# A change to a kernel

A Trainium2 kernel in raw Bass for eight cores. Each change is traced through the code before it is run; then its result is given, and at the end why.

## The inputs

From the reference program:

~~~python
D_MODEL = 1024
BATCH = 4
SEQ = 8192
DEPTH = 1
GRID_W = 64
CTX_LEN = 256
HEAD_DIM = 64
N_HEADS_DIFF = 8
N_HEADS_NA = 8
DIFF_QK_WIDTH = N_HEADS_DIFF * 2 * HEAD_DIM
DIFF_V_WIDTH = N_HEADS_DIFF * 2 * HEAD_DIM
NA_WIDTH = N_HEADS_NA * HEAD_DIM
IN_WIDTH = 2 * DIFF_QK_WIDTH + DIFF_V_WIDTH + 3 * NA_WIDTH + 2 * D_MODEL
NA_KH = 8
NA_KW = 16
Q_BLOCK = 128
ROPE_BASE = 10000.0
N_GROUPS = 4
EXPERTS_PER_GROUP = 8
N_EXPERTS = N_GROUPS * EXPERTS_PER_GROUP
TOP_K_IN_GROUP = 2
EXPERT_HIDDEN = 512
NORM_EPS = 1e-6
kernel_name = "hybrid_diffattn_natten_hmoe_block"
def setup_inputs(seed: int = 0) -> dict:
    key = jax.random.key(seed)
    ks = jax.random.split(key, 32)
    f32 = jnp.float32
    L, D = DEPTH, D_MODEL
    def nrm(k, shape, scale):
        return jax.random.normal(k, shape, f32) * scale
    def gain(k, shape):
        return 1.0 + 0.02 * jax.random.normal(k, shape, f32)
    return {
        "x": nrm(ks[0], (BATCH, SEQ, D), 1.0),
        "c": nrm(ks[1], (BATCH, D), 1.0),
        "ctx": nrm(ks[2], (BATCH, CTX_LEN, D), 1.0),
        "c_ctx": nrm(ks[3], (D,), 1.0),
        "w_ada": nrm(ks[4], (L, D, 6 * D), 0.5 * D ** -0.5),
        "b_ada": nrm(ks[5], (L, 6 * D), 0.02),
        "norm1_w": gain(ks[6], (L, D)),
        "norm2_w": gain(ks[7], (L, D)),
        "w_in": nrm(ks[8], (L, D, IN_WIDTH), D ** -0.5),
        "q_norm_a": gain(ks[9], (L, HEAD_DIM)),
        "k_norm_a": gain(ks[10], (L, HEAD_DIM)),
        "lambda_q1": nrm(ks[11], (L, HEAD_DIM), 0.1),
        "lambda_k1": nrm(ks[12], (L, HEAD_DIM), 0.1),
        "lambda_q2": nrm(ks[13], (L, HEAD_DIM), 0.1),
        "lambda_k2": nrm(ks[14], (L, HEAD_DIM), 0.1),
        "subln_a": gain(ks[15], (L, 2 * HEAD_DIM)),
        "q_norm_b": gain(ks[16], (L, HEAD_DIM)),
        "k_norm_b": gain(ks[17], (L, HEAD_DIM)),
        "na_rel_bias": nrm(ks[18], (L, N_HEADS_NA, 2 * NA_KH - 1, 2 * NA_KW - 1), 0.1),
        "w_branch_a": nrm(ks[19], (L, DIFF_V_WIDTH, D), DIFF_V_WIDTH ** -0.5),
        "w_branch_b": nrm(ks[20], (L, NA_WIDTH, D), NA_WIDTH ** -0.5),
        "w_out": nrm(ks[21], (L, D, D), D ** -0.5),
        "w_router_group": nrm(ks[22], (L, D, N_GROUPS), D ** -0.5),
        "b_router_group": nrm(ks[23], (L, N_GROUPS), 0.01),
        "w_router_expert": nrm(ks[24], (L, N_GROUPS, D, EXPERTS_PER_GROUP), D ** -0.5),
        "b_router_expert": nrm(ks[25], (L, N_GROUPS, EXPERTS_PER_GROUP), 0.01),
        "w_expert_gate": nrm(ks[26], (L, N_EXPERTS, D, EXPERT_HIDDEN), D ** -0.5),
        "w_expert_up": nrm(ks[27], (L, N_EXPERTS, D, EXPERT_HIDDEN), D ** -0.5),
        "w_expert_down": nrm(ks[28], (L, N_EXPERTS, EXPERT_HIDDEN, D), EXPERT_HIDDEN ** -0.5),
    }
~~~

## The kernel

This version passes the check below. Parts that the changes do not touch are left out, as marked.

~~~python
import contextlib
import numpy as np
import concourse.bass as bass
import concourse.mybir as mybir
from concourse.bass_utils import run_bass_kernel_spmd
F32 = mybir.dt.float32
BF16 = mybir.dt.bfloat16
I32 = mybir.dt.int32
AF = mybir.ActivationFunctionType
ALU = mybir.AluOpType
AX = mybir.AxisListType
D = 1024
# ... lines 13 to 22 left out
class Buf:
    __slots__ = ("name", "lw", "rd")
    def __init__(self, name=""):
        self.name = name
        self.lw = None
        self.rd = []
class Prog:
# ... lines 30 to 39 left out
        self.waited = {e: {} for e in self.ENGS}
# ... lines 41 to 43 left out
    def _mksem(self, name):
        self.nsem += 1
        return self.stack.enter_context(self.nc.semaphore(f"{name}_{self.nsem}"))
# ... lines 47 to 49 left out
    def init_dma_pool(self, n, n_sw=8):
        for _ in range(n):
            self.dma_pool.append([self._mksem("dma"), 0])
        self.sw_pool = [[self._mksem("swdma"), 0] for _ in range(n_sw)]
# ... lines 54 to 62 left out
    def _wait(self, eng, h):
        if h is None:
            return
        sem, val, _ = h
# ... lines 67 to 92 left out
    def op(self, eng, fn, reads=(), writes=(), extra=(), inc=True):
        self._deps(eng, reads, writes, extra)
        self.ninstr += 1
        if not inc:
            self.q[eng].append(lambda e, fn=fn: fn(e))
            return None
        if self.cnt[eng] >= SEM_LIMIT:
            self._newsem(eng)
        self.cnt[eng] += 1
        sem = self.cur[eng]
        h = (sem, self.cnt[eng], eng)
        self.q[eng].append(lambda e, fn=fn, sem=sem: fn(e).then_inc(sem, 1))
        self._commit(h, reads, writes)
        return h
    def dma(self, eng, out, in_, reads=(), writes=(), extra=(), **kw):
        self._deps(eng, reads, writes, extra)
        slot = self._dma_slot(eng)
        if slot[1] > 0:
            self._wait(eng, (slot[0], slot[1], "dma"))
        if slot[1] >= SEM_LIMIT * 16:
            slot[0] = self._mksem("dma")
            slot[1] = 0
        sem = slot[0]
        slot[1] += 16
        h = (sem, slot[1], "dma")
        self.q[eng].append(lambda e, out=out, in_=in_, sem=sem, kw=kw:
                           e.dma_start(out=out, in_=in_, **kw).then_inc(sem, 16))
        self.ninstr += 1
        self._commit(h, reads, writes)
        return h
    def idma(self, fn, reads=(), writes=(), eng="pool"):
# ... lines 124 to 128 left out
            slot[0] = self._mksem("dma")
# ... lines 130 to 132 left out
        h = (sem, slot[1], "dma")
# ... lines 134 to 141 left out
    def flush(self):
        self.wait_all_dma("sync")
        with self.nc.Block() as block:
            m = {"sync": block.sync, "act": block.scalar, "pool": block.gpsimd,
                 "pe": block.tensor, "dve": block.vector}
            for e in self.ENGS:
                fns = self.q[e]
                if not fns:
                    continue
                def body(engine, fns=fns):
                    for f in fns:
                        f(engine)
                m[e](body)
        self.q = {e: [] for e in self.ENGS}
class Ctx:
    pass
def build(debug=(), upto=99, opts=None):
    opts = opts or {}
    nc = bass.Bass("TRN2", target_bir_lowering=False)
    K = Ctx()
    K.nc = nc
    def din(name, shape, dt=F32):
        return nc.dram_tensor(name, list(shape), dt, kind="ExternalInput").ap()
    def dscr(name, shape, dt):
        kind = "ExternalOutput" if name in debug else "Internal"
        return nc.dram_tensor(name, list(shape), dt, kind=kind).ap()
    I = {}
# ... lines 169 to 174 left out
    I["b_ada"] = din("b_ada", [1, 6 * D])
    I["norm1_w"] = din("norm1_w", [1, D])
    I["norm2_w"] = din("norm2_w", [1, D])
    I["w_in"] = din("w_in", [D, INW])
    for n in ("q_norm_a", "k_norm_a", "lambda_q1", "lambda_k1", "lambda_q2", "lambda_k2", "q_norm_b", "k_norm_b"):
        I[n] = din(n, [1, 64])
    I["subln_a"] = din("subln_a", [1, 128])
    I["nabias"] = din("nabias", [2, 8, 8, 128, 512])
    I["w_branch_a"] = din("w_branch_a", [D, D])
    I["w_branch_b"] = din("w_branch_b", [512, D])
    I["w_out"] = din("w_out", [D, D])
# ... lines 186 to 191 left out
    S = {}
    S["M"] = dscr("M", [2, 6 * D], F32)
    S["QTA"] = dscr("QTA", [8, 128, NOWN], BF16)
    S["KTA"] = dscr("KTA", [8, 128, NKA], BF16)
    S["VA"] = dscr("VA", [NKA, 1024], BF16)
    S["QTB"] = dscr("QTB", [4, 128, NOWN], BF16)
# ... lines 198 to 203 stand in the diff
    S["HX2"] = dscr("HX2", [NOWN, D], BF16)
    S["Y"] = dscr("Y", [NSLOT * 128, D], F32)
    S["WG16"] = dscr("WG16", [32 * 128, 8 * 512], BF16)
    S["WU16"] = dscr("WU16", [32 * 128, 8 * 512], BF16)
    S["WD16"] = dscr("WD16", [32 * 128, 4 * D], BF16)
    K.I, K.S, K.out = I, S, out
    with contextlib.ExitStack() as gst:
        P = Prog(nc, gst)
        P.init_dma_pool(12)
        K.P = P
        K.ident = gst.enter_context(nc.sbuf_tensor("ident", [128, 128], F32))
        K.identb = gst.enter_context(nc.sbuf_tensor("identb", [128, 128], BF16))
        K.b_ident = Buf("ident")
        K.b_identb = Buf("identb")
# ... lines 218 to 220 left out
             reads=[K.b_ident], writes=[K.b_ident])
        P.op("pool", lambda e: e.tensor_copy(K.identb[:], K.ident[:]), reads=[K.b_ident], writes=[K.b_identb])
        K.ccT = gst.enter_context(nc.sbuf_tensor("ccT", [128, 8, 2], F32))
        K.b_ccT = Buf("ccT")
        phase1(K)
# ... lines 226 to 234 stand in the diff
def load_bcast(K, P, tile, dram_row, buf):
    return P.dma("sync", tile, dram_row.partition_broadcast(128), writes=[buf])
def phase1(K):
    nc, P, I, S = K.nc, K.P, K.I, K.S
    with contextlib.ExitStack() as st:
        sb = lambda n, s, d: st.enter_context(nc.sbuf_tensor(n, s, d))
        ps = lambda n, s, d: st.enter_context(nc.psum_tensor(n, s, d))
        NCH = 9
        NXT = 3
        Wb = sb("p1_W", [128, 8, NCH * 512], BF16)
        b_W = [[Buf() for _ in range(8)] for _ in range(NCH)]
        winv = I["w_in"].rearrange("(kc p) n -> p kc n", p=128)
        def load_w(c):
            for kc in range(8):
                P.dma("pool", Wb[:, kc, c * 512:(c + 1) * 512], winv[:, kc, c * 512:(c + 1) * 512], writes=[b_W[c][kc]])
        xT = [sb(f"p1_xT{i}", [128, 8, 256], F32) for i in range(NXT)]
        b_xT = [Buf() for _ in range(NXT)]
# ... lines 252 to 254 left out
        b_xt = [Buf() for _ in range(3)]
# ... lines 256 to 259 left out
        b_rc, b_rs = [Buf() for _ in range(3)], [Buf() for _ in range(3)]
# ... lines 261 to 271 left out
        b_sq = [Buf() for _ in range(3)]
# ... lines 273 to 279 left out
        b_ra, b_rb, b_na, b_tn, b_ss8, b_r8 = [[Buf() for _ in range(NU)] for _ in range(6)]
        vg = [sb(f"p1_vg{i}", [128, 512], BF16) for i in range(6)]
        b_vg = [Buf() for _ in range(6)]
# ... lines 283 to 289 left out
        NPC = 5
        pc = [ps(f"p1_pc{i}", [128, 512], F32) for i in range(NPC)]
        b_pc = [Buf() for _ in range(NPC)]
        pRB = ps("p1_pRB", [128, 512], F32)
        b_pRB = Buf()
        pTb = [ps(f"p1_pTb{i}", [128, 8, 128], BF16) for i in range(2)]
        b_pTb = [Buf(), Buf()]
        cnt = {"pc": 0, "pTb": 0, "sq": 0, "vg": 0, "u": 0}
        groups = [(18 + j, "B") for j in range(14)] + [(32, "C")] + [(16, "B1"), (17, "B1")] + [(j, "A") for j in range(16)]
        NG = len(groups)
        chunks_of = {"B": [2, 3, 4, 5], "B1": [2, 3, 7, 4, 5, 8], "C": [2, 3, 7, 4, 5, 8], "A": [2, 3, 7, 4, 5, 8, 0, 1, 6]}
# ... lines 301 to 327 left out
        for h in range(2):
            P.dma("sync", bad[h], I["b_ada"][:, h * D:(h + 1) * D].partition_broadcast(2), writes=[b_bad[h]])
# ... lines 330 to 343 left out
        wav = I["w_ada"].rearrange("(kc p) n -> p kc n", p=128)
# ... lines 345 to 353 left out
        for kc in range(8):
# ... lines 355 to 357 left out
        for c in range(8):
            pi = c % NPC
# ... lines 360 to 422 left out
        def chunk(i, c):
# ... lines 424 to 427 left out
            pi = cnt["pc"] % NPC
# ... lines 429 to 470 left out
        def fin1(i, u):
            k = units[(i, u)]
            n = 16 if groups[i // 2][1] == "B" else 24
            P.op("dve", lambda e: e.tensor_scalar(out=ss8[k][:, 0:n], in0=ss8[k][:, 0:n], scalar1=1.0 / 64, scalar2=EPS,
                                                  op0=ALU.mult, op1=ALU.add), reads=[b_ss8[k]], writes=[b_ss8[k]])
            P.op("pool", lambda e: e.tensor_tensor(out=r8[k][:, 0:n], in0=ss8[k][:, 0:n], in1=nhalf[:, 0:n], op=ALU.pow),
                 reads=[b_ss8[k], b_c], writes=[b_r8[k]])
        def fin2(i, u):
            k = units[(i, u)]
            n = 16 if groups[i // 2][1] == "B" else 24
            t3 = tn[k][:].rearrange("p (a b) -> p a b", b=64)
            P.op("dve", lambda e: e.tensor_tensor(out=ra[k][:], in0=ra[k][:], in1=rb[k][:], op=ALU.add), reads=[b_ra[k], b_rb[k]], writes=[b_ra[k]])
# ... lines 483 to 487 left out
        def fin3(i, u):
# ... lines 489 to 492 left out
            for (nt, off, stg, b_stg) in ([(8, 0, stA[u][d], b_stA[u][d])] + ([] if kind == "B" else [(4, 8, stB[u][d], b_stB[u][d])])):
                qi = cnt["pTb"] % 2
                cnt["pTb"] += 1
                for jj in range(nt):
                    P.op("pe", lambda e, jj=jj, off=off, qi=qi: e.transpose(pTb[qi][:, jj, :], tn[k][:, (off + jj) * 128:(off + jj + 1) * 128], K.identb[:]),
                         reads=[b_tn[k], K.b_identb], writes=[b_pTb[qi]], inc=(jj == nt - 1))
                P.op("act", lambda e, nt=nt, qi=qi, stg=stg: e.copy(out=stg[:, :, t * 128:(t + 1) * 128], in_=pTb[qi][:, 0:nt, :]),
                     reads=[b_pTb[qi]], writes=[b_stg])
            if t == 1:
# ... lines 502 to 504 left out
                if kind != "B":
# ... lines 506 to 521 left out
        for g in range(NG):
# ... lines 523 to 526 left out
            for t in range(2):
                i = 2 * g + t
                for x, c in enumerate(ch):
# ... lines 530 to 536 left out
                    lastk = 3 if kind == "B" else 7
# ... lines 538 to 547 left out
def phase2(K, heads=range(8), qblocks=range(8), precast=True):
    nc, P, I, S = K.nc, K.P, K.I, K.S
    NKT = NKA // 128
    with contextlib.ExitStack() as st:
        sb = lambda n, s, d: st.enter_context(nc.sbuf_tensor(n, s, d))
        ps = lambda n, s, d: st.enter_context(nc.psum_tensor(n, s, d))
# ... lines 554 to 556 left out
        b_KT, b_QT, b_V = [Buf(), Buf()], [Buf(), Buf()], [Buf(), Buf()]
        for i in range(2):
            P.op("pool", lambda e, i=i: e.memset(V[i][:, :, 128:130], 1.0), writes=[b_V[i]])
        lv = sb("p2_lv", [128, 4, 64], F32)
        b_lv = Buf()
        for i, n in enumerate(("lambda_q1", "lambda_k1", "lambda_q2", "lambda_k2")):
# ... lines 563 to 569 left out
        P.op("dve", lambda e: e.tensor_reduce(out=lsum[:], in_=lprod[:], axis=AX.X, op=ALU.add), reads=[b_lam], writes=[b_lam])
        P.op("act", lambda e: e.activation(out=lsum[:], in_=lsum[:], func=AF.Exp), reads=[b_lam], writes=[b_lam])
        P.op("dve", lambda e: e.tensor_tensor(out=lam[:], in0=lsum[:, 0:1], in1=lsum[:, 1:2], op=ALU.subtract), reads=[b_lam], writes=[b_lam])
        P.op("dve", lambda e: e.tensor_scalar(out=lam[:], in0=lam[:], scalar1=LAM_INIT, scalar2=None, op0=ALU.add), reads=[b_lam], writes=[b_lam])
# ... lines 574 to 576 left out
        P.op("dve", lambda e: e.tensor_scalar(out=gsub[:], in0=gsub[:], scalar1=1.0 - LAM_INIT, scalar2=None, op0=ALU.mult),
             reads=[b_gsub], writes=[b_gsub])
        nhalf = sb("p2_nhalf", [128, 1], F32)
        b_nhalf = Buf()
        P.op("pool", lambda e: e.memset(nhalf[:], -0.5), writes=[b_nhalf])
# ... lines 582 to 588 stand in the diff
        pt = [sb(f"p2_pt{i}", [128, 1024], BF16) for i in range(NPT)]
        b_pt = [Buf() for _ in range(NPT)]
        def acc(j):
            return pO[j // 3][:, (j % 3) * 129:(j % 3) * 129 + 129]
        osb = [sb(f"p2_osb{i}", [128, 8, 129], F32) for i in range(2)]
        b_osb = [Buf(), Buf()]
# ... lines 595 to 609 left out
        def load_head(h, par):
            P.dma("sync", KT[par][:], S["KTA"][h], writes=[b_KT[par]])
            P.dma("sync", QT[par][:], S["QTA"][h], writes=[b_QT[par]])
            vv = S["VA"][:, h * 128:(h + 1) * 128].rearrange("(kt p) d -> p kt d", p=128)
            for k0 in range(0, NKT, 22):
                P.dma("sync", V[par][:, k0:k0 + 22, 0:128], vv[:, k0:k0 + 22, :], writes=[b_V[par]])
        heads = list(heads)
        qblocks = list(qblocks)
        its = [(hi, h, qb, kt) for hi, h in enumerate(heads) for qb in qblocks for kt in range(NKT)]
        def emit_S(n):
            if n >= len(its):
                return
            hi, h, qb, kt = its[n]
            par = hi % 2
            sp = n % 2
            P.op("pe", lambda e: e.matmul(pS[sp][:, 0:512], lhsT=KT[par][0:64, kt * 128:(kt + 1) * 128],
                                          rhs=QT[par][0:64, qb * 512:(qb + 1) * 512], start=True, stop=True, tile_position=(0, 0)),
                 reads=[b_KT[par], b_QT[par]], writes=[b_pS[sp]], inc=False)
            P.op("pe", lambda e: e.matmul(pS[sp][:, 512:1024], lhsT=KT[par][64:128, kt * 128:(kt + 1) * 128],
                                          rhs=QT[par][64:128, qb * 512:(qb + 1) * 512], start=True, stop=True, tile_position=(64, 0)),
# ... lines 630 to 638 stand in the diff
            P.op("dve", lambda e: e.tensor_tensor(out=o2s[:], in0=ob3[:, 4:8, 0:128], in1=rz[:, 4:8].unsqueeze(2).to_broadcast([128, 4, 128]), op=ALU.mult),
                 reads=[b_osb[oi], b_rz], writes=[b_f])
            P.op("dve", lambda e: e.tensor_tensor(out=o1s[:], in0=ob3[:, 0:4, 0:128], in1=rz[:, 0:4].unsqueeze(2).to_broadcast([128, 4, 128]), op=ALU.mult),
                 reads=[b_osb[oi], b_rz], writes=[b_f])
            P.op("dve", lambda e: e.tensor_tensor(out=o1s[:], in0=o1s[:], in1=o2s[:], op=ALU.subtract), reads=[b_f], writes=[b_f])
            P.op("dve", lambda e: e.tensor_tensor(out=osq[:], in0=o1s[:], in1=o1s[:], op=ALU.mult), reads=[b_f], writes=[b_f])
            P.op("dve", lambda e: e.tensor_reduce(out=oss[:], in_=osq[:], axis=AX.X, op=ALU.add), reads=[b_f], writes=[b_oss])
            P.op("dve", lambda e: e.tensor_scalar(out=oss[:], in0=oss[:], scalar1=1.0 / 128, scalar2=EPS, op0=ALU.mult, op1=ALU.add),
# ... lines 647 to 650 left out
            P.op("dve", lambda e: e.tensor_tensor(out=onb[oi][:], in0=o1s[:], in1=gsub[:].unsqueeze(1).to_broadcast([128, 4, 128]), op=ALU.mult),
                 reads=[b_f, b_gsub], writes=[b_on[oi]])
        def fin_part2(h, qb, oi):
            for qi in range(4):
                P.op("pe", lambda e, qi=qi: e.transpose(pTr[:, qi, :], onb[oi][:, qi, :], K.identb[:]),
                     reads=[b_on[oi], K.b_identb], writes=[b_pTr], inc=(qi == 3))
# ... lines 657 to 668 stand in the diff
                nch, dst = 4, S["WD16"]
            else:
                v = (I["w_expert_gate"] if m == "g" else I["w_expert_up"])[e].rearrange("(c p) n -> p c n", p=128)
                t3 = cst[m][par][:].rearrange("p (a b) -> p a b", b=512)
                nch, dst = 8, (S["WG16"] if m == "g" else S["WU16"])
# ... lines 674 to 698 stand in the diff
        fin = 0
        pending = None
        ucast = 0
        for n, (hi, h, qb, kt) in enumerate(its):
            par = hi % 2
            if qb == qblocks[0] and kt == 0 and hi + 1 < len(heads):
                load_head(heads[hi + 1], (hi + 1) % 2)
            sp = n % 2
            pi = n % NPT
            P.op("act", lambda e, sp=sp, pi=pi: e.activation(out=pt[pi][:], in_=pS[sp][:], func=AF.Exp, scale=0.125),
                 reads=[b_pS[sp]], writes=[b_pt[pi]])
            emit_S(n + 2)
            for j in range(8):
                half, qi = j // 4, j % 4
# ... lines 713 to 722 stand in the diff
                emit_cast(ucast)
                ucast += 1
            if kt == NKT - 1:
                if pending is not None:
                    fin_part2(*pending)
                oi = fin % 2
                fin += 1
                fin_part1(oi)
                pending = (h, qb, oi)
        if pending is not None:
            fin_part2(*pending)
# ... lines 734 to 737 left out
def phase3(K, pairs=range(4), slots=range(8)):
    nc, P, I, S = K.nc, K.P, K.I, K.S
    NKT = NKB // 128
    with contextlib.ExitStack() as st:
        sb = lambda n, s, d: st.enter_context(nc.sbuf_tensor(n, s, d))
        ps = lambda n, s, d: st.enter_context(nc.psum_tensor(n, s, d))
# ... lines 744 to 747 left out
        b_V2 = [[Buf(), Buf()] for _ in range(2)]
# ... lines 749 to 753 left out
        b_bstg = [Buf() for _ in range(8)]
        pairs = list(pairs)
        bunits = [(v, t, hh) for v in range(2) for t in range(8) for hh in range(2)]
        def load_pair(pi_):
# ... lines 758 to 760 left out
            vv = S["VB"][:, j * 128:(j + 1) * 128].rearrange("(kt p) (hh d) -> p kt hh d", p=128, hh=2)
# ... lines 762 to 776 left out
        pS = [ps(f"p3_pS{i}", [128, 1024], F32) for i in range(2)]
        b_pS = [Buf(), Buf()]
        pO = [ps(f"p3_pO{i}", [128, 512], F32) for i in range(2)]
        b_pO = Buf()
        pTr = ps("p3_pTr", [128, 8, 128], BF16)
        b_pTr = Buf()
        NPT = 3
        et = [sb(f"p3_et{i}", [128, 1024], BF16) for i in range(NPT)]
        b_et = [Buf() for _ in range(NPT)]
        pm = [sb(f"p3_pm{i}", [128, 1024], BF16) for i in range(NPT)]
        b_pm = [Buf() for _ in range(NPT)]
# ... lines 788 to 793 left out
        def acc(hh, qi):
            return pO[hh][:, qi * 65:qi * 65 + 65]
# ... lines 796 to 804 left out
        b_osb = [Buf(), Buf()]
# ... lines 806 to 810 left out
        def emit_S(m):
# ... lines 812 to 818 left out
            P.op("pe", lambda e: e.matmul(pS[sp][:, 0:512], lhsT=KT[0:64, kti * 128:(kti + 1) * 128],
                                          rhs=QT[0:64, s * 512:(s + 1) * 512], start=True, stop=True, tile_position=(0, 0)),
                 reads=[b_KT2[pp], b_QT2[pp]], writes=[b_pS[sp]], inc=False)
# ... lines 822 to 824 left out
        def fin_part1(oi):
            for hh in range(2):
                P.op("dve", lambda e, hh=hh: e.tensor_copy(osb[oi][:, hh, :], pO[hh][:, 0:260]), reads=[b_pO], writes=[b_osb[oi]])
            o4 = osb[oi][:].rearrange("p h (q c) -> p (h q) c", c=65)
            P.op("dve", lambda e: e.reciprocal(out=rz[:].unsqueeze(2), in_=o4[:, :, 64:65]), reads=[b_osb[oi]], writes=[b_rz])
            for hh in range(2):
                P.op("dve", lambda e, hh=hh: e.tensor_tensor(out=onb[oi][:, :, hh * 64:(hh + 1) * 64], in0=o4[:, hh * 4:(hh + 1) * 4, 0:64],
                                                             in1=rz[:, hh * 4:(hh + 1) * 4].unsqueeze(2).to_broadcast([128, 4, 64]), op=ALU.mult),
                     reads=[b_osb[oi], b_rz], writes=[b_on[oi]])
        def fin_part2(j, s, oi):
            for qi in range(4):
                P.op("pe", lambda e, qi=qi: e.transpose(pTr[:, qi, :], onb[oi][:, qi, :], K.identb[:]),
                     reads=[b_on[oi], K.b_identb], writes=[b_pTr], inc=(qi == 3))
            P.op("dve", lambda e: e.tensor_copy(oT[oi][:].rearrange("p (a b) -> p a b", b=128), pTr[:, 0:4, :]),
                 reads=[b_pTr], writes=[b_oT[oi]])
            P.dma("sync", S["OBT"][j][:, s * 512:(s + 1) * 512], oT[oi][:], reads=[b_oT[oi]])
        emit_S(0)
        emit_S(1)
        pending = None
        gd = ge = 8
        for m, (pi_, si, idx) in enumerate(its3):
# ... lines 846 to 848 left out
            if idx == 0:
                if si == 0:
# ... lines 851 to 857 left out
                    gd = ge = 0 if nxt is not None else 8
                    if nxt is not None:
                        load_pair(nxt)
                if nxt is not None:
# ... lines 862 to 869 left out
            sp, pi = m % 2, m % NPT
            P.op("act", lambda e, sp=sp, pi=pi: e.activation(out=et[pi][:], in_=pS[sp][:], func=AF.Exp, scale=0.125),
                 reads=[b_pS[sp]], writes=[b_et[pi]])
            emit_S(m + 2)
            if idx < 8:
                P.op("dve", lambda e, pi=pi, v=v, idx=idx, EB=EB: e.tensor_tensor(out=pm[pi][:], in0=et[pi][:],
                                                                                  in1=EB[:, v, idx, :, :].rearrange("p a b -> p (a b)"), op=ALU.mult),
                     reads=[b_et[pi], b_EB2[pp]], writes=[b_pm[pi]])
                src_t, b_src = pm[pi], b_pm[pi]
            else:
                src_t, b_src = et[pi], b_et[pi]
            for hh in range(2):
                for qi in range(4):
                    P.op("pe", lambda e, hh=hh, qi=qi, src_t=src_t, kti=kti, idx=idx, V=V: e.matmul(
                        acc(hh, qi), lhsT=src_t[:, hh * 512 + qi * 128: hh * 512 + (qi + 1) * 128], rhs=V[:, kti, hh, 0:65],
                        start=(idx == 0 and qi == 0), stop=(idx == 9), skip_group_check=True),
                         reads=[b_src] + b_V2[pp], writes=[b_pO], inc=(hh == 1 and qi == 3))
            if idx == 4 and pending is not None:
                fin_part2(*pending)
                pending = None
            if idx == 9:
                if pending is not None:
                    fin_part2(*pending)
                oi = fin % 2
                fin += 1
                fin_part1(oi)
                pending = (j, s, oi)
        if pending is not None:
            fin_part2(*pending)
        P.wait_all_dma("sync")
# ... lines 900 to 939 stand in the diff
        def load_blk(b):
# ... lines 941 to 955 stand in the diff
        ga1 = sb("p4_ga1", [128, D], F32)
        g2 = sb("p4_g2", [128, D], F32)
        sh2 = sb("p4_sh2", [128, D], F32)
        brt = sb("p4_brt", [128, 36], F32)
        b_ga1, b_g2, b_sh2, b_brt, b_c = Buf(), Buf(), Buf(), Buf(), Buf()
        xm = [sb(f"p4_xm{i}", [128, D], F32) for i in range(2)]
        b_xm = [Buf(), Buf()]
        load_bcast(K, P, ga1[:], S["M"][0:1, 2048:3072], b_ga1)
        load_bcast(K, P, sh2[:], S["M"][0:1, 3072:4096], b_sh2)
        load_bcast(K, P, g2[:], S["M"][0:1, 4096:5120], b_g2)
        load_bcast(K, P, xm[0][:], I["norm2_w"], b_xm[0])
        load_bcast(K, P, brt[:], I["b_router"], b_brt)
        P.op("dve", lambda e: e.scalar_tensor_tensor(out=g2[:], in0=g2[:], scalar=1.0, in1=xm[0][:], op0=ALU.add, op1=ALU.mult),
# ... lines 969 to 977 stand in the diff
        yT = [sb(f"p4_yT{i}", [128, 8, 512], BF16) for i in range(2)]
        b_yT = [Buf(), Buf()]
        junk = sb("p4_junk", [128, D], BF16)
        b_junk = Buf()
        ss = [sb(f"p4_ss{i}", [128, 1], F32) for i in range(2)]
# ... lines 983 to 987 left out
        b_hTf = Buf()
        hb = [sb(f"p4_hb{i}", [128, D], BF16) for i in range(2)]
        b_hb = [Buf(), Buf()]
        lgT = sb("p4_lgT", [36, 256], F32)
# ... lines 992 to 1019 stand in the diff
            yd = b % 2
            u0 = t * 128
            for c in range(2):
                for kc in range(8):
                    P.op("pe", lambda e, c=c, kc=kc: e.matmul(pC[:, c * 512:(c + 1) * 512], lhsT=yT[yd][:, kc, q * 128:(q + 1) * 128],
                                                             rhs=Wo[:, kc, c * 512:(c + 1) * 512], start=(kc == 0), stop=(kc == 7)),
                         reads=[b_yT[yd], b_Wo[kc]], writes=[b_pC], inc=(kc == 7 and c == 1))
            P.op("dve", lambda e: e.tensor_tensor(out=xm[d][:], in0=pC[:], in1=ga1[:], op=ALU.mult), reads=[b_pC, b_ga1], writes=[b_xm[d]])
            P.op("dve", lambda e: e.tensor_tensor(out=xm[d][:], in0=xm[d][:], in1=xt[t % 3][:], op=ALU.add), reads=[b_xm[d], b_xt[t % 3]], writes=[b_xm[d]])
# ... lines 1029 to 1031 left out
            P.op("dve", lambda e: e.tensor_scalar(out=ss[d][:], in0=ss[d][:], scalar1=1.0 / D, scalar2=EPS, op0=ALU.mult, op1=ALU.add),
                 reads=[b_ss[d]], writes=[b_ss[d]])
            P.op("pool", lambda e: e.tensor_tensor(out=rstd[d][:], in0=ss[d][:], in1=nhalf[:], op=ALU.pow), reads=[b_ss[d], b_c], writes=[b_rstd[d]])
        def part2b(t):
# ... lines 1036 to 1039 left out
            P.op("dve", lambda e: e.tensor_tensor(out=hx2[d][:], in0=hx2[d][:], in1=sh2[:], op=ALU.add), reads=[b_hx2[d], b_sh2], writes=[b_hx2[d]])
            P.op("act", lambda e: e.copy(out=hb[d][:], in_=hx2[d][:]), reads=[b_hx2[d]], writes=[b_hb[d]])
            P.dma("sync", S["HX2"][u0:u0 + 128, :], hb[d][:], reads=[b_hb[d]])
        def part3(t):
            d, h = t % 2, t % 2
            pXv = pX[:].rearrange("p (a b) -> p a b", b=128)
            for kc in range(8):
                P.op("pe", lambda e, kc=kc: e.transpose(pXv[:, kc, :], hx2[d][:, kc * 128:(kc + 1) * 128], K.ident[:]),
                     reads=[b_hx2[d], K.b_ident], writes=[b_pX], inc=(kc == 7))
            P.op("act", lambda e: e.copy(out=hTf[:, :, h * 128:(h + 1) * 128], in_=pXv), reads=[b_pX], writes=[b_hTf])
        def part4(t):
            for kc in range(8):
                P.op("pe", lambda e, kc=kc: e.matmul(pB[0:36, 0:256], lhsT=Wr[:, kc, :], rhs=hTf[:, kc, :], start=(kc == 0), stop=(kc == 7)),
                     reads=[b_hTf, b_Wr], writes=[b_pB], inc=(kc == 7))
            P.op("act", lambda e: e.copy(out=lgT[:], in_=pB[0:36, 0:256]), reads=[b_pB], writes=[b_lgT])
        def part5(t):
            for q in range(2):
                P.op("pe", lambda e, q=q: e.transpose(pB[:, q * 36:q * 36 + 36], lgT[:, q * 128:(q + 1) * 128], K.ident[0:36, 0:36]),
                     reads=[b_lgT, K.b_ident], writes=[b_pB], inc=(q == 1))
            P.op("dve", lambda e: e.tensor_tensor(out=LG[:, t - 1:t + 1, :], in0=pB[:, 0:72].rearrange("p (q c) -> p q c", q=2),
                                                  in1=brt[:].unsqueeze(1).to_broadcast([128, 2, 36]), op=ALU.add),
                 reads=[b_pB, b_brt], writes=[b_LG])
# ... lines 1062 to 1075 left out
        for b in range(NBK):
# ... lines 1077 to 1084 left out
        for q in range(4):
            t = (NBK - 1) * 4 + q
# ... lines 1087 to 1112 left out
        def first_max(src, m, key, keyc, n, mask):
            V(lambda e: e.tensor_reduce(out=m, in_=src, axis=AX.X, op=ALU.max))
            V(lambda e: e.tensor_tensor(out=key, in0=src, in1=m.unsqueeze(2).to_broadcast([128, 32, n]), op=ALU.is_equal))
# ... lines 1116 to 1122 left out
        V(lambda e: e.tensor_tensor(out=el.rearrange("p t (g x) -> p t g x", x=8), in0=LG[:, :, 4:36].rearrange("p t (g x) -> p t g x", x=8),
                                    in1=gq[:].unsqueeze(3).to_broadcast([128, 32, 4, 8]), op=ALU.add))
        first_max(el, m1[:], ky, ek[:], 32, RT[:, :, 0:32])
# ... lines 1126 to 1135 left out
def phase4s(K):
    nc, P, I, S = K.nc, K.P, K.I, K.S
    RT, b_RT = K.RT, K.b_RT
    IOA = bass.IndirectOffsetOnAxis
    with contextlib.ExitStack() as st:
        sb = lambda n, s, d: st.enter_context(nc.sbuf_tensor(n, s, d))
        ps = lambda n, s, d: st.enter_context(nc.psum_tensor(n, s, d))
# ... lines 1143 to 1192 left out
        cs = [sb(f"r_cs{i}", [128, 32, 32], F32) for i in range(2)]
# ... lines 1194 to 1280 left out
        NH = 16
# ... lines 1282 to 1287 left out
        for h in range(4):
            d = h % 2
            hs = slice(h * NH, (h + 1) * NH)
            j0 = (h * NH) % 32
# ... lines 1292 to 1328 left out
        py = [ptflat, pwflat]
# ... lines 1330 to 1423 left out
def _na_bias_tables(rel_bias, half):
    pad = np.concatenate([rel_bias.reshape(8, -1), np.full((8, 1), NEG, np.float32)], axis=1)
    out = np.empty((2, 8, 8, 128, 512), np.float32)
    for v, slot in enumerate((0, 3)):
# ... lines 1428 to 1434 left out
        kc = np.arange(64)[None, :, None, None]
        qw = np.arange(64)[None, None, None, :]
        r0 = np.clip(qg - 4, 0, 120)
        c0 = np.clip(qw - 8, 0, 48)
# ... lines 1439 to 1473 left out
def kernel(**inputs):
    nc, _ = build()
# ... lines 1476 to 1486 left out
~~~

## The check

Each version is built for the chip and then run in the instruction-level simulator with its race detector on. The run must end, and the outputs must be finite and agree with the reference within bounds. A version can fail by a data race, a semaphore race, a deadlock, NaN or inf, wrong values, a read of memory that it has not written, or a refusal by the build. The simulator fills memory that was never written with NaN and refuses most reads of bytes that still belong to an earlier tile.

## Change 1, to the kernel above

~~~diff
--- before.py
+++ after.py
@@ -198,6 +198,7 @@
     S["KTB"] = dscr("KTB", [4, 128, NKB], BF16)
     S["VB"] = dscr("VB", [NKB, 512], BF16)
     S["HXT"] = dscr("HXT", [16, 128, 2048], BF16)
+    S["GT"] = dscr("GT", [8, 8, 128, 2, 512], F32)
     S["OAT"] = dscr("OAT", [8, 128, NOWN], BF16)
     S["OBT"] = dscr("OBT", [4, 128, NOWN], BF16)
     S["XMID"] = dscr("XMID", [NOWN, D], F32)
@@ -226,9 +227,11 @@
         P.flush()
         phase2(K)
         P.flush()
-        phase3(K)
-        P.flush()
-        phase4(K)
+        with contextlib.ExitStack() as wst:
+            merge_weights(K, wst)
+            phase3(K)
+            P.flush()
+            phase4(K, wst)
         P.flush()
         K.ninstr = P.ninstr
     return nc, K
@@ -582,7 +585,7 @@
         pS = [ps(f"p2_pS{i}", [128, 1024], F32) for i in range(2)]
         b_pS = [Buf(), Buf()]
         pO = [ps(f"p2_pO{i}", [128, 512], F32) for i in range(3)]
-        b_pO = Buf()
+        b_pO = [Buf() for _ in range(3)]
         pTr = ps("p2_pTr", [128, 8, 128], BF16)
         b_pTr = Buf()
         NPT = 3
@@ -630,9 +633,9 @@
                  reads=[b_KT[par], b_QT[par]], writes=[b_pS[sp]])
         def fin_part1(oi):
             ob3 = osb[oi]
-            P.op("dve", lambda e: e.tensor_copy(ob3[:, 0:3, :], pO[0][:, 0:387].rearrange("p (a b) -> p a b", b=129)), reads=[b_pO], writes=[b_osb[oi]])
-            P.op("dve", lambda e: e.tensor_copy(ob3[:, 3:6, :], pO[1][:, 0:387].rearrange("p (a b) -> p a b", b=129)), reads=[b_pO], writes=[b_osb[oi]])
-            P.op("dve", lambda e: e.tensor_copy(ob3[:, 6:8, :], pO[2][:, 0:258].rearrange("p (a b) -> p a b", b=129)), reads=[b_pO], writes=[b_osb[oi]])
+            for bk, (j0, j1) in enumerate(((0, 3), (3, 6), (6, 8))):
+                P.op("dve", lambda e, bk=bk, j0=j0, j1=j1: e.tensor_copy(ob3[:, j0:j1, :], pO[bk][:, 0:(j1 - j0) * 129].rearrange("p (a b) -> p a b", b=129)),
+                     reads=[b_pO[bk]], writes=[b_osb[oi]])
             P.op("dve", lambda e: e.reciprocal(out=rz[:].unsqueeze(2), in_=ob3[:, :, 128:129]), reads=[b_osb[oi]], writes=[b_rz])
             P.op("dve", lambda e: e.tensor_scalar(out=rz[:, 4:8], in0=rz[:, 4:8], scalar1=lam[:, 0:1], scalar2=None, op0=ALU.mult),
                  reads=[b_rz, b_lam], writes=[b_rz])
@@ -657,12 +660,12 @@
             P.op("dve", lambda e: e.tensor_copy(oT[oi][:].rearrange("p (a b) -> p a b", b=128), pTr[:, 0:4, :]),
                  reads=[b_pTr], writes=[b_oT[oi]])
             P.dma("sync", S["OAT"][h][:, qb * 512:(qb + 1) * 512], oT[oi][:], reads=[b_oT[oi]])
-        cst = {m: [sb(f"p2_cst_{m}{i}", [128, 4096], BF16) for i in range(2)] for m in "gud"}
-        b_cst = {m: [[Buf() for _ in range(8)] for _ in range(2)] for m in "gud"}
+        cst = {m: [sb(f"p2_cst_{m}{i}", [128, 4096], BF16) for i in range(1)] for m in "gud"}
+        b_cst = {m: [[Buf() for _ in range(8)] for _ in range(1)] for m in "gud"}
         units = [(e, m) for e in range(32) for m in "gud"] if precast else []
         def emit_cast(u):
             e, m = units[u]
-            par = e % 2
+            par = 0
             if m == "d":
                 v = I["w_expert_down"][e].rearrange("(c p) n -> p c n", p=128)
                 t3 = cst[m][par][:].rearrange("p (a b) -> p a b", b=D)
@@ -674,25 +677,69 @@
             for c in range(nch):
                 P.dma("pool", t3[:, c, :], v[:, c, :], writes=[b_cst[m][par][c]])
             P.dma("sync", dst[e * 128:(e + 1) * 128, :], cst[m][par][:], reads=b_cst[m][par][0:nch])
-        wa2 = [sb(f"p2_wa{i}", [128, 8, 256], F32) for i in range(2)]
-        bad2 = [sb(f"p2_bad{i}", [2, 256], F32) for i in range(2)]
-        mo2 = [sb(f"p2_mo{i}", [2, 256], F32) for i in range(2)]
+        wa2 = [sb(f"p2_wa{i}", [128, 8, 128], F32) for i in range(2)]
+        bad2 = [sb(f"p2_bad{i}", [2, 128], F32) for i in range(2)]
+        mo2 = [sb(f"p2_mo{i}", [2, 128], F32) for i in range(2)]
         b_wa2, b_bad2, b_mo2 = [Buf(), Buf()], [Buf(), Buf()], [Buf(), Buf()]
         wav = I["w_ada"].rearrange("(kc p) n -> p kc n", p=128)
         pM = pTr[:].rearrange("p a b -> p (a b)").bitcast(F32)
         def ada_step(c, kt):
-            d, c0 = c % 2, 2048 + c * 256
+            d, c0 = c % 2, 2048 + c * 128
             if kt == 2:
-                P.dma("sync", wa2[d][:], wav[:, :, c0:c0 + 256], writes=[b_wa2[d]])
-                P.dma("sync", bad2[d][:], I["b_ada"][:, c0:c0 + 256].partition_broadcast(2), writes=[b_bad2[d]])
-            if 30 <= kt < 46 and kt % 2 == 0:
-                kc = (kt - 30) // 2
-                P.op("pe", lambda e: e.matmul(pM[0:2, 0:256], lhsT=K.ccT[:, kc, :], rhs=wa2[d][:, kc, :], start=(kc == 0), stop=(kc == 7)),
-                     reads=[K.b_ccT, b_wa2[d]], writes=[b_pTr])
-            if kt == 48:
-                P.op("dve", lambda e: e.tensor_tensor(out=mo2[d][:], in0=pM[0:2, 0:256], in1=bad2[d][:], op=ALU.add),
+                P.dma("sync", wa2[d][:], wav[:, :, c0:c0 + 128], writes=[b_wa2[d]])
+                P.dma("sync", bad2[d][:], I["b_ada"][:, c0:c0 + 128].partition_broadcast(2), writes=[b_bad2[d]])
+            if 49 <= kt < 65 and kt % 2 == 1:
+                kc = (kt - 49) // 2
+                P.op("pe", lambda e: e.matmul(pM[0:2, 0:128], lhsT=K.ccT[:, kc, :], rhs=wa2[d][:, kc, :], start=(kc == 0), stop=(kc == 7)),
+                     reads=[K.b_ccT, b_wa2[d]], writes=[b_pTr], inc=(kc == 7))
+            if kt == 64:
+                P.op("dve", lambda e: e.tensor_tensor(out=mo2[d][:], in0=pM[0:2, 0:128], in1=bad2[d][:], op=ALU.add),
                      reads=[b_pTr, b_bad2[d]], writes=[b_mo2[d]])
-                P.dma("sync", S["M"][:, c0:c0 + 256], mo2[d][:], reads=[b_mo2[d]])
+                P.dma("sync", S["M"][:, c0:c0 + 128], mo2[d][:], reads=[b_mo2[d]])
+        Wgt = sb("p2_Wgt", [128, 8, D], BF16)
+        b_Wgt = [Buf() for _ in range(8)]
+        ghx = [sb(f"p2_ghx{i}", [128, 2, 8, 256], BF16) for i in range(2)]
+        b_ghx = [Buf(), Buf()]
+        gout = [sb(f"p2_gout{i}", [128, 512], F32) for i in range(2)]
+        b_gout = [Buf(), Buf()]
+        winv = I["w_in"].rearrange("(kc p) n -> p kc n", p=128)
+        NGT = 128
+        def gate_load(blk):
+            if blk >= 16:
+                return
+            for q in range(2):
+                P.dma("sync", ghx[blk % 2][:, q, :, :].rearrange("p k t -> p (k t)"), S["HXT"][2 * (blk % 8) + q], writes=[b_ghx[blk % 2]])
+        def gate_weights(gate):
+            for kc in range(8):
+                P.dma("pool", Wgt[:, kc, :], winv[:, kc, 4608 + gate * D:4608 + (gate + 1) * D], writes=[b_Wgt[kc]])
+        def gate_mm(u, kc):
+            blk, j = u // 8, u % 8
+            d = blk % 2
+            P.op("pe", lambda e: e.matmul(pM[:, 0:512].rearrange("p (q t) -> p q t", q=2), lhsT=Wgt[:, kc, j * 128:(j + 1) * 128], rhs=ghx[d][:, :, kc, :],
+                                          start=(kc == 0), stop=(kc == 7)),
+                 reads=(b_Wgt if kc == 7 else [b_Wgt[kc]]) + [b_ghx[d]], writes=[b_pTr], inc=(kc == 7))
+        def gate_out(u):
+            blk, j = u // 8, u % 8
+            o = u % 2
+            P.op("dve", lambda e: e.tensor_copy(gout[o][:], pM[:, 0:512]), reads=[b_pTr], writes=[b_gout[o]])
+            P.dma("sync", S["GT"][blk % 8, j, :, blk // 8, :], gout[o][:], reads=[b_gout[o]])
+            if j == 7:
+                gate_load(blk + 2)
+            if u == NGT // 2 - 1:
+                gate_weights(1)
+        def gate_step(nb, kt, ada):
+            first, step, second = (15, 2, 32) if ada else (15, 3, 40)
+            for x, t0 in ((0, first), (1, second)):
+                u = 2 * nb + x
+                if u >= NGT:
+                    continue
+                if t0 <= kt < t0 + 8 * step and (kt - t0) % step == 0:
+                    gate_mm(u, (kt - t0) // step)
+                if kt == t0 + 7 * step + 1:
+                    gate_out(u)
+        gate_weights(0)
+        gate_load(0)
+        gate_load(1)
         load_head(heads[0], 0)
         emit_S(0)
         emit_S(1)
@@ -713,10 +760,12 @@
                 P.op("pe", lambda e, j=j, half=half, qi=qi, pi=pi, par=par, kt=kt: e.matmul(
                     acc(j), lhsT=pt[pi][:, half * 512 + qi * 128: half * 512 + (qi + 1) * 128], rhs=V[par][:, kt, 0:129],
                     start=(kt == 0 and j % 3 == 0), stop=(kt == NKT - 1), skip_group_check=True),
-                     reads=[b_pt[pi], b_V[par]], writes=[b_pO], inc=(j == 7))
-            if 1 <= hi * 8 + qb <= 16:
-                ada_step(hi * 8 + qb - 1, kt)
-            if kt == 20 and pending is not None:
+                     reads=[b_pt[pi], b_V[par]], writes=[b_pO[j // 3]], inc=(j in (2, 5, 7)))
+            nb = hi * len(qblocks) + qb
+            gate_step(nb, kt, 1 <= nb <= 32)
+            if 1 <= nb <= 32:
+                ada_step(nb - 1, kt)
+            if kt == 12 and pending is not None:
                 fin_part2(*pending)
                 pending = None
             if n % 43 == 5 and ucast < len(units):
@@ -900,40 +949,45 @@
 BIG = 1.0e4
 NLANE = 4
 LANE = NSLOT // NLANE
-def phase4(K):
-    nc = K.nc
-    with contextlib.ExitStack() as st:
-        K.RT = st.enter_context(nc.sbuf_tensor("r_RT", [128, 32, 66], F32))
-        K.b_RT = Buf("RT")
+def merge_weights(K, wst):
+    nc, P, I = K.nc, K.P, K.I
+    K.RT = wst.enter_context(nc.sbuf_tensor("r_RT", [128, 32, 66], F32))
+    K.b_RT = Buf("RT")
+    K.mst = contextlib.ExitStack()
+    sb = lambda n, s, d: K.mst.enter_context(nc.sbuf_tensor(n, s, d))
+    K.Wa = sb("p4_Wa", [128, 8, D], BF16)
+    K.Wbb = sb("p4_Wb", [128, 4, D], BF16)
+    K.Wo = sb("p4_Wo", [128, 8, D], BF16)
+    K.b_Wa, K.b_Wb, K.b_Wo = [[Buf() for _ in range(8)] for _ in range(3)]
+    for (W, b_W, v, nk) in ((K.Wa, K.b_Wa, I["w_branch_a"].rearrange("(kc p) n -> p kc n", p=128), 8),
+                            (K.Wbb, K.b_Wb, I["w_branch_b"].rearrange("(kc p) n -> p kc n", p=128), 4),
+                            (K.Wo, K.b_Wo, I["w_out"].rearrange("(kc p) n -> p kc n", p=128), 8)):
+        for kc in range(nk):
+            P.dma("pool", W[:, kc, :], v[:, kc, :], writes=[b_W[kc]])
+def phase4(K, wst):
+    with K.mst:
         phase4a(K)
         K.P.flush()
-        phase4s(K)
+    phase4s(K)
 def phase4a(K):
     nc, P, I, S = K.nc, K.P, K.I, K.S
     RT, b_RT = K.RT, K.b_RT
     with contextlib.ExitStack() as st:
         sb = lambda n, s, d: st.enter_context(nc.sbuf_tensor(n, s, d))
         ps = lambda n, s, d: st.enter_context(nc.psum_tensor(n, s, d))
-        Wga = sb("p4_Wga", [128, 8, D], BF16)
-        Wgb = sb("p4_Wgb", [128, 8, D], BF16)
-        Wa = sb("p4_Wa", [128, 8, D], BF16)
-        Wbb = sb("p4_Wb", [128, 4, D], BF16)
-        Wo = sb("p4_Wo", [128, 8, D], BF16)
+        Wa, Wbb, Wo, b_Wa, b_Wb, b_Wo = K.Wa, K.Wbb, K.Wo, K.b_Wa, K.b_Wb, K.b_Wo
         Wr = sb("p4_Wr", [128, 8, 36], F32)
-        b_Wga, b_Wgb, b_Wa, b_Wb, b_Wo = [[Buf() for _ in range(8)] for _ in range(5)]
         b_Wr = Buf()
-        winv = I["w_in"].rearrange("(kc p) n -> p kc n", p=128)
-        for (W, b_W, v, nk) in ((Wga, b_Wga, winv[:, :, 4608:5632], 8), (Wgb, b_Wgb, winv[:, :, 5632:6656], 8),
-                                (Wa, b_Wa, I["w_branch_a"].rearrange("(kc p) n -> p kc n", p=128), 8),
-                                (Wbb, b_Wb, I["w_branch_b"].rearrange("(kc p) n -> p kc n", p=128), 4),
-                                (Wo, b_Wo, I["w_out"].rearrange("(kc p) n -> p kc n", p=128), 8)):
-            for kc in range(nk):
-                P.dma("pool", W[:, kc, :], v[:, kc, :], writes=[b_W[kc]])
         NBK = 8
-        hxb_ = [sb(f"p4_hx{i}", [128, 2, 8, 256], BF16) for i in range(2)]
+        NGB = 6
+        gt = [sb(f"p4_gt{i}", [128, 2, 512], F32) for i in range(NGB)]
+        b_gt = [Buf() for _ in range(NGB)]
+        def load_gt(m):
+            if m >= 8 * NBK:
+                return
+            P.dma("sync", gt[m % NGB][:], S["GT"][m // 8, m % 8], writes=[b_gt[m % NGB]])
         oaT = [sb(f"p4_oaT{i}", [128, 8, 512], BF16) for i in range(2)]
         obT = [sb(f"p4_obT{i}", [128, 4, 512], BF16) for i in range(2)]
-        b_hx = [[Buf(), Buf()] for _ in range(2)]
         b_oa, b_ob = [Buf(), Buf()], [Buf(), Buf()]
         xt = [sb(f"p4_xt{i}", [128, D], F32) for i in range(3)]
         b_xt = [Buf() for _ in range(3)]
@@ -941,15 +995,16 @@
             if b >= NBK:
                 return
             d = b % 2
-            for q in range(2):
-                P.dma("sync", hxb_[d][:, q, :, :].rearrange("p k t -> p (k t)"), S["HXT"][2 * b + q], writes=[b_hx[d][q]])
             P.dma("sync", oaT[d][:], S["OAT"][:, :, b * 512:(b + 1) * 512].rearrange("h p t -> p h t"), writes=[b_oa[d]])
             P.dma("sync", obT[d][:], S["OBT"][:, :, b * 512:(b + 1) * 512].rearrange("h p t -> p h t"), writes=[b_ob[d]])
         def load_x(t):
             if t >= 32:
                 return
             P.dma("sync", xt[t % 3][:], I["xall"][t * 128:(t + 1) * 128, :], writes=[b_xt[t % 3]])
+        load_gt(0)
         load_blk(0)
+        for m in range(1, NGB - 1):
+            load_gt(m)
         load_x(0)
         load_x(1)
         P.dma("sync", Wr[:], I["w_router"].rearrange("(kc p) n -> p kc n", p=128), writes=[b_Wr])
@@ -969,9 +1024,8 @@
              reads=[b_g2, b_xm[0]], writes=[b_g2])
         nhalf = sb("p4_nhalf", [128, 1], F32)
         P.op("pool", lambda e: e.memset(nhalf[:], -0.5), writes=[b_c])
-        sga = [sb(f"p4_sga{i}", [128, 512], BF16) for i in range(2)]
-        sgb = [sb(f"p4_sgb{i}", [128, 512], BF16) for i in range(2)]
-        b_sga, b_sgb = [Buf(), Buf()], [Buf(), Buf()]
+        sgab = [sb(f"p4_sgab{i}", [128, 2, 512], BF16) for i in range(2)]
+        b_sgab = [Buf(), Buf()]
         t1 = sb("p4_t1", [128, 512], F32)
         t2 = sb("p4_t2", [128, 512], F32)
         b_t1, b_t2 = Buf(), Buf()
@@ -992,28 +1046,26 @@
         b_lgT = Buf()
         LG = sb("p4_LG", [128, 32, 36], F32)
         b_LG = Buf()
-        pGa, pGb, pA, pB = [ps(f"p4_p{n}", [128, 512], F32) for n in ("Ga", "Gb", "A", "B")]
-        b_pGa, b_pGb, b_pA, b_pB = Buf(), Buf(), Buf(), Buf()
+        pAs, pBs = [[ps(f"p4_p{n}{i}", [128, 512], F32) for i in range(2)] for n in "AB"]
+        b_pAs, b_pBs = [Buf(), Buf()], [Buf(), Buf()]
+        pB, b_pB = pBs[1], b_pBs[1]
         pC = ps("p4_pC", [128, D], F32)
         pX = ps("p4_pX", [128, D], F32)
         b_pC, b_pX = Buf(), Buf()
         def part1(b, j):
             d, s = b % 2, j % 2
             cs = slice(j * 128, (j + 1) * 128)
-            for (pt_, b_p, W, b_W) in ((pGa, b_pGa, Wga, b_Wga), (pGb, b_pGb, Wgb, b_Wgb)):
-                for kc in range(8):
-                    P.op("pe", lambda e, kc=kc, pt_=pt_, W=W: e.matmul(pt_[:].rearrange("p (q t) -> p q t", q=2), lhsT=W[:, kc, cs], rhs=hxb_[d][:, :, kc, :],
-                                                                      start=(kc == 0), stop=(kc == 7)),
-                         reads=[b_hx[d][0], b_hx[d][1], b_W[kc]], writes=[b_p], inc=(kc == 7))
-            for (pt_, b_p, W, b_W, src, b_s, nk) in ((pA, b_pA, Wa, b_Wa, oaT[d], b_oa[d], 8), (pB, b_pB, Wbb, b_Wb, obT[d], b_ob[d], 4)):
+            m = b * 8 + j
+            load_gt(m + NGB - 1)
+            P.op("act", lambda e: e.activation(out=sgab[s][:], in_=gt[m % NGB][:], func=AF.Sigmoid), reads=[b_gt[m % NGB]], writes=[b_sgab[s]])
+            pA, b_pA, pBj, b_pBj = pAs[s], b_pAs[s], pBs[s], b_pBs[s]
+            for (pt_, b_p, W, b_W, src, b_s, nk) in ((pA, b_pA, Wa, b_Wa, oaT[d], b_oa[d], 8), (pBj, b_pBj, Wbb, b_Wb, obT[d], b_ob[d], 4)):
                 for kc in range(nk):
                     P.op("pe", lambda e, kc=kc, pt_=pt_, W=W, src=src, nk=nk: e.matmul(pt_[:], lhsT=W[:, kc, cs], rhs=src[:, kc, :],
                                                                                       start=(kc == 0), stop=(kc == nk - 1)),
                          reads=[b_s, b_W[kc]], writes=[b_p], inc=(kc == nk - 1))
-            P.op("act", lambda e: e.activation(out=sga[s][:], in_=pGa[:], func=AF.Sigmoid), reads=[b_pGa], writes=[b_sga[s]])
-            P.op("act", lambda e: e.activation(out=sgb[s][:], in_=pGb[:], func=AF.Sigmoid), reads=[b_pGb], writes=[b_sgb[s]])
-            P.op("dve", lambda e: e.tensor_tensor(out=t1[:], in0=pA[:], in1=sga[s][:], op=ALU.mult), reads=[b_pA, b_sga[s]], writes=[b_t1])
-            P.op("dve", lambda e: e.tensor_tensor(out=t2[:], in0=pB[:], in1=sgb[s][:], op=ALU.mult), reads=[b_pB, b_sgb[s]], writes=[b_t2])
+            P.op("dve", lambda e: e.tensor_tensor(out=t1[:], in0=pA[:], in1=sgab[s][:, 0, :], op=ALU.mult), reads=[b_pA, b_sgab[s]], writes=[b_t1])
+            P.op("dve", lambda e: e.tensor_tensor(out=t2[:], in0=pBj[:], in1=sgab[s][:, 1, :], op=ALU.mult), reads=[b_pBj, b_sgab[s]], writes=[b_t2])
             P.op("dve", lambda e: e.tensor_tensor(out=yT[d][:, j, :], in0=t1[:], in1=t2[:], op=ALU.add), reads=[b_t1, b_t2], writes=[b_yT[d]])
         def part2(t):
             b, q, d = t // 4, t % 4, t % 2
~~~

### Trace

1. The hunks in order.
   - New DRAM scratch `GT` [8,8,128,2,512] F32.
   - `build`: `merge_weights` runs before `phase3`; `phase4(K, wst)`.
   - phase2: `b_pO` becomes three Bufs, one per PSUM bank; `fin_part1` copies are split by bank.
   - phase2: `cst` goes from two buffers to one.
   - phase2: ada chunks shrink from 256 to 128 columns, on new kt slots.
   - phase2: the gate matmuls (`Wgt`, `ghx`, `gout`, in the `pTr` bank) are added.
   - phase2 loop: increments at j 2, 5, 7; `gate_step`; `fin_part2` moves from kt 20 to kt 12.
   - phase4: weights come from `K`; the gate projection is replaced by the 6-slot `gt` ring; `pA`/`pB` are doubled.

2. `GT` indices. `gate_out` writes `S["GT"][blk % 8, j, :, blk // 8, :]` with blk = u//8. u=0 writes [0,0,:,0,:], u=63 writes [7,7,:,0,:], u=64 writes [0,0,:,1,:], u=127 writes [7,7,:,1,:]. All 128 slices are written, provided nb reaches 63: 8 heads × 8 qblocks, u = 2nb+x, so 126 and 127 at nb=63. Gate 0 uses columns 4608..5631 and gate 1 uses 5632..6655, the old `Wga` and `Wgb` ranges. The reader takes `GT[m//8, m%8]`, and planes 0 and 1 multiply pA and pB. `flush` waits all DMAs on sync between phases.

3. `b_pO` split. Do increments at j in (2, 5, 7) cover each bank? j//3 gives 0,0,0,1,1,1,2,2, so the last write of each bank commits that bank's Buf. `fin_part1` copies columns 0..387, 0..387, 0..258 under matching Bufs. At the next kt=0, j=0 waits for the bank-0 copy, and PE may then write bank 0 while DVE reads bank 1. The PSUM page of the Trainium skill says different banks do not collide, and `start` fires at j=0, 3, 6, once per bank. This closes.

4. Single `cst`. Each cast's DMA writes `b_cst[m][0][c]`, whose reader is the earlier store, so it waits for that. Could pool and sync block each other? Every wait targets an instruction emitted earlier in the one Python order, so the graph has no cycle. Casts at n%43==5 give 99 chances in 4224 iterations (NKT 66) for 96 units.

5. The shared `pTr` bank. Do the groups overlap? `load_head` steps by 22 and NKA = 8448 follows from 33 groups of 256, so NKT=66.
   - With ada (nb 1..32): fin_part2 at kt 12; gate A kt 15,17..29, copy at 30; gate B kt 32..46, copy at 47; ada kc 0..7 at kt 49,51..63, DVE at 64.
   - Without ada: gate A 15,18..36, copy 37; gate B 40..61, copy 62.
   
   No group starts before the previous copy is emitted. Each `start=True` matmul lists `b_pTr` in writes, so it waits for the DVE reader. The last copy at 64 (or 62) precedes the next block's kt 12 transposes, which wait on it too. `first_mm` clearing the whole bank harms no open group.

6. Unincremented matmuls. `op(..., inc=False)` returns before `_commit`, so kc 0..6 leave no reader record. Is a reload then unprotected? kc=7 reads all of `b_Wgt` and `b_ghx[d]`, and commits. The PSUM and tensor pages say MATMULs complete in program order, so that one increment covers the earlier seven. `gate_weights(1)` is called at u=63's `gate_out`, after that commit; u=64 starts at nb=32 kt 15 and waits on each `b_Wgt[kc]`. `gate_load(blk+2)` comes after j==7. The ada group commits `b_wa2` at kc=7, and the reload two chunks later waits on it.

7. Ada coverage. nb 1..32 gives c 0..31, c0 = 2048 to 6016, ending at 6144, the same range as sixteen chunks of 256. Output pM[0:2,0:128] matches `mo2`.

8. Gate operand shapes. `ghx[d][:, :, kc, :]` is [128,2,256] bf16 and the output view (q t) is 2×256 = 512 fp32, one bank. HXT rows 2b and 2b+1 are the ones phase4 read before, and phase1 ends with a flush. The DVE copy PSUM to SBUF fp32 is legal, and the load with cast is issued on pool, as the DMA page requires.

9. SBUF in phase2: Wgt 16384 + ghx 16384 + gout 4096 = 36864 added. Removed: cst 24576, wa2 8192, bad2 and mo2 2048, in all 34816. Growth is 2 KiB, small beside 34816 freed.

10. SBUF in phase3: does the resident 40960 (weights) + 8448 (RT) fit? Several allocation lines are left out. Sizes inferable from use: KT 2×9728, QT 2×8192, V about 2×10032, EB 2×32768, staging 16384, et and pm 12288, osb 4160, onb and oT 4096, in all 158368. Adding 49408 and about 832 of globals gives 208608 against about 208 KiB. This is tight, and the hidden lines prevent an exact total; nothing printed exceeds the limit.

11. Lifetimes. RT enters `wst`; the weights enter `K.mst`; phase3's stack closes before phase4a opens its own. `with K.mst` unwinds the weights after the flush, before `phase4s`, while RT stays. The nesting is last in, first out. `merge_weights` runs after phase2's flush, so no phase2 access is in flight.

12. Weight handles across phases. In phase4, PE waits on `K.b_Wa[kc]` with an old DMA semaphore value. Could another increment meet it? `dma` waits for a slot's previous value before reusing it, so the counts are serial, and flush has already seen them complete. The wait is on a value already passed.

13. The `gt` ring. Loads 0..4 are issued first; `part1` with m loads m+5 into slot (m+5)%6, last read by unit m−1. m=0 fills slot 5; m=1 reloads slot 0 after unit 0's activation, through `b_gt`; m=58 loads 63; m=59 and later return. This needs part1 called in m order, and the calling loop is partly left out. The activation output [128,2,512] matches `sgab`; DVE reads planes 0 and 1, and the next write to `sgab[s]` waits on those reads.

14. PSUM in phase4a: pA 2, pB 2, pC 2, pX 2 = 8 banks. `pB, b_pB = pBs[1], b_pBs[1]` lets the router share a bank with odd j under the same Buf, so both directions are ordered. The bound names `pA`, `pBj`, `m` are locals of each call, so the deferred lambdas keep their values. `pB` is no longer rebound inside part1, so part4 and part5 use the intended tile.

15. Weighing. No printed line leaves an access unordered, a byte unwritten or a group clobbered. The riskiest new access is the gate accumulation in the bank shared with transposes and ada; the kt slots plus `writes=[b_pTr]` close it. What remains is the phase3 space total and hidden call order. The forecast is a pass.

Verdict before the run: it passes the check (chance of passing: 83 in 100).

### Result

The version passed the check. It also gave the right result on a Trainium2 chip.

## Why change 1 passed

A near version failed with a data race:

~~~text
RaceCondition: Single-core race (core 0)
READ(p2_Wgt) without proper synchronization with prior op WRITE(p2_Wgt) that updates swdma_17 to 832, but this READ only waited on swdma_17 >= 784. The prior op is SDMA packets on SWDGE queue 0 (qPoolDynamic) engines 0,1,2,3,4,5,6,7,8,9,10,11,12,13,14,15 (#408 on engine 0).
Prior Instruction I-28108 :  PL DMACopy out=[dt.bfloat16@p2_Wgt_set:[[8192, 128], [1, 1024]]] in=[dt.float32@w_in_set+5632:[[6656, 128], [1, 1024]]] queue=qPoolDynamic mode=Copy oob_is_err=True cce_op=AluOpType.bypass single_packet=False ant_dge_precooked=False  update:S[swdma_17]+=16
[cut]
~~~

From that version to this one:

~~~diff
--- before.py
+++ after.py
@@ -718,5 +718,5 @@
             P.op("pe", lambda e: e.matmul(pM[:, 0:512].rearrange("p (q t) -> p q t", q=2), lhsT=Wgt[:, kc, j * 128:(j + 1) * 128], rhs=ghx[d][:, :, kc, :],
                                           start=(kc == 0), stop=(kc == 7)),
-                 reads=[b_Wgt[kc], b_ghx[d]], writes=[b_pTr], inc=(kc == 7))
+                 reads=(b_Wgt if kc == 7 else [b_Wgt[kc]]) + [b_ghx[d]], writes=[b_pTr], inc=(kc == 7))
         def gate_out(u):
             blk, j = u // 8, u % 8
~~~

The easiest break is the reload of `Wgt`. `gate_weights(1)`, called at `u == NGT // 2 - 1`, overwrites all eight `Wgt[:, kc, :]` slices that gate-0 matmuls read. In `op`, `inc=False` returns before `self._commit(h, reads, writes)`, so matmuls kc 0 to 6 leave no reader record. The line `reads=(b_Wgt if kc == 7 else [b_Wgt[kc]]) + [b_ghx[d]]` makes the one committed matmul a reader of all eight Bufs. Each reload then waits for it, and the tensor page of the Trainium skill says MATMULs complete in program order, so that one increment covers kc 0 to 6.

The near version listed only `b_Wgt[kc]`, so slices 0 to 6 had no recorded PE reader. Its message shows this: a DMACopy from `w_in_set+5632`, the first row of gate 1's kc 0, brings `swdma_17` to 832, while the READ of `p2_Wgt` had waited only for 784. The reader is not named. It is likely a gate-0 matmul that Pool's reload overtook, since a gate-1 matmul at kc 0 lists `b_Wgt[0]` as a read and should wait for 832. The deciding rule comes from the code: an uncommitted access orders nothing later.

The trace in hindsight. The forecast was right. Step 6 decided it: it found that unincremented matmuls leave no record and that kc=7 covers all eight Bufs, the very line the near version lacked. Step 15 nevertheless ranked the shared `pTr` bank as riskiest; the near failure was in `Wgt`.

Step 14 is false in "`pB` is no longer rebound inside part1": the old `part1` never rebound it, using `pt_` over the outer tiles.

The other numbers recount: 99 cast chances, 2048 bytes of phase2 growth, about 208600 bytes in phase3. Step 10 inferred shapes from left-out allocations, step 5 took NKA from the group list, and step 13 needed a partly hidden call order. The pass settles that phase3 fits and that the ring's order holds.

To carry over. When a chain of matmuls commits its reads only on the last one, check that this last one lists every buffer the chain read, before any of them is reloaded by another queue.
